# A change to a kernel

A Trainium2 kernel in raw Bass. Each change is traced through the code before it is run; then its result is given, and at the end why.

## The inputs

From the reference program:

~~~python
D_MODEL = 1024
BATCH = 1
SEQ = 256
DEPTH = 2
DEC_BATCH = 8
DEC_SEQ = 4
PAST_LEN = 2048
PAGE_SIZE = 128
N_A_LAYERS = DEPTH // 2
N_B_LAYERS = DEPTH - N_A_LAYERS
N_DENSE = (DEPTH + 1) // 2
N_MOE = DEPTH // 2
CONV_CH = D_MODEL
CONV_W = 31
HEAD_DIM = 64
N_HEADS = D_MODEL // HEAD_DIM
N_KV_HEADS = 4
GROUP = N_HEADS // N_KV_HEADS
WINDOW = 128
BLOCK = WINDOW
NUM_BUCKETS = 32
MAX_DISTANCE = 128
D_FF = 2816
N_EXPERTS = 8
TOP_K = 2
D_FF_EXPERT = 3584
EPS = 1e-6
kernel_name = 'yoco_conformer_swa_sink_moe_step'
_drawn_inputs = setup_inputs
def setup_inputs(seed: int = 0) -> dict:
    key = jax.random.key(seed)
    ks = iter(jax.random.split(key, 40))
    def nrm(shape, scale):
        return jax.random.normal(next(ks), shape, jnp.float32) * scale
    def gain(shape):
        return 1.0 + nrm(shape, 0.02)
    HD = N_HEADS * HEAD_DIM
    return {
        'x_prompt': nrm((BATCH, SEQ, D_MODEL), 1.0),
        'x_sample': nrm((DEC_BATCH, DEC_SEQ, D_MODEL), 1.0),
        'state_conv': nrm((N_A_LAYERS, DEC_BATCH, CONV_W - 1, CONV_CH), 0.5),
        'cache_k_win': nrm((DEC_BATCH, WINDOW, N_KV_HEADS, HEAD_DIM), 1.0),
        'cache_v_win': nrm((DEC_BATCH, WINDOW, N_KV_HEADS, HEAD_DIM), 1.0),
        'g_conv_norm': gain((N_A_LAYERS, D_MODEL)),
        'w_pw1': nrm((N_A_LAYERS, D_MODEL, 2 * CONV_CH), D_MODEL ** -0.5),
        'b_pw1': nrm((N_A_LAYERS, 2 * CONV_CH), 0.02),
        'w_dw': nrm((N_A_LAYERS, CONV_W, CONV_CH), CONV_W ** -0.5),
        'b_dw': nrm((N_A_LAYERS, CONV_CH), 0.02),
        'g_ln': gain((N_A_LAYERS, CONV_CH)),
        'b_ln': nrm((N_A_LAYERS, CONV_CH), 0.02),
        'w_pw2': nrm((N_A_LAYERS, CONV_CH, D_MODEL), CONV_CH ** -0.5),
        'b_pw2': nrm((N_A_LAYERS, D_MODEL), 0.02),
        'g_kv_norm': gain((D_MODEL,)),
        'w_kv': nrm((D_MODEL, 2 * N_KV_HEADS * HEAD_DIM), D_MODEL ** -0.5),
        'g_k_norm': gain((HEAD_DIM,)),
        'g_attn_norm': gain((N_B_LAYERS, D_MODEL)),
        'w_q': nrm((N_B_LAYERS, D_MODEL, HD), D_MODEL ** -0.5),
        'g_q_norm': gain((N_B_LAYERS, HEAD_DIM)),
        'sinks': nrm((N_B_LAYERS, N_HEADS), 1.0),
        'w_o': nrm((N_B_LAYERS, HD, D_MODEL), HD ** -0.5),
        'rel_bias': nrm((NUM_BUCKETS, N_HEADS), 0.5),
        'g_ffn_norm': gain((N_DENSE, D_MODEL)),
        'w_gate': nrm((N_DENSE, D_MODEL, D_FF), D_MODEL ** -0.5),
        'w_up': nrm((N_DENSE, D_MODEL, D_FF), D_MODEL ** -0.5),
        'w_down': nrm((N_DENSE, D_FF, D_MODEL), D_FF ** -0.5),
        'g_moe_norm': gain((N_MOE, D_MODEL)),
        'w_router': nrm((N_MOE, D_MODEL, N_EXPERTS), D_MODEL ** -0.5),
        'w_e_gate': nrm((N_MOE, N_EXPERTS, D_MODEL, D_FF_EXPERT), D_MODEL ** -0.5),
        'w_e_up': nrm((N_MOE, N_EXPERTS, D_MODEL, D_FF_EXPERT), D_MODEL ** -0.5),
        'w_e_down': nrm((N_MOE, N_EXPERTS, D_FF_EXPERT, D_MODEL), D_FF_EXPERT ** -0.5),
    }
def setup_inputs(seed=0):
    import zlib
    import numpy as np
    out = dict(_drawn_inputs(seed))
    spreads = {}
    factors = {'g_kv_norm': 8.09,
     'g_attn_norm': 27.073,
     'g_q_norm': 35.761,
     'sinks': 18.446,
     'g_ffn_norm': 3.633,
     'b_ln': 2.754,
     'g_moe_norm': 8.0}
    for name, (base, spread) in spreads.items():
        noise = np.random.default_rng([zlib.crc32(name.encode()), seed]).standard_normal(out[name].shape)
        drawn = base * np.exp(spread * noise) if base else spread * noise
        out[name] = __import__('jax').numpy.asarray(drawn.astype(out[name].dtype))
    for name, factor in factors.items():
        out[name] = (out[name] * factor).astype(out[name].dtype)
    return out
~~~

## The kernel

This version passes the check below. Parts that the changes do not touch are left out, as marked.

~~~python
from contextlib import ExitStack
import numpy as np
import concourse.bass as bass
from concourse import mybir
F32 = mybir.dt.float32
F32R = mybir.dt.float32r
I32 = mybir.dt.int32
ALU = mybir.AluOpType
ACT = mybir.ActivationFunctionType
AX = mybir.AxisListType
P = 128
D = 1024
KT_D = D // P
SEQ, NB, DS = 256, 8, 4
NS = NB * DS
T = SEQ + NS
TT = [(0, 128), (128, 128), (256, NS)]
CW = 31
HD, NH, NKV, GR = 64, 16, 4, 4
WIN = 128
FF, FE, NE, TOP_K = 2816, 3584, 8, 2
# ... lines 22 to 25 left out
UNIT = 2048
# ... lines 27 to 31 left out
RAW = 4
SLOTS = 128
PASSES = -(-T // SLOTS)
PLACE_AT = 4
GATHER_AT = 11
# ... lines 37 to 49 stand in the diff
U_GU = [U_PW2 + KT_D // 2, 0]
U_DOWN = [U_GU[0] + FH, 0]
U_GU[1] = U_DOWN[0] + DOWN_UNITS
U_DOWN[1] = U_GU[1] + FH
U_K = U_DOWN[1] + DOWN_UNITS
U_V = U_K + 1
U_Q = U_V + 1
U_O = U_Q + KT_D // 2
DENSE = U_O + KT_D // 2
DOWN_LAST = KT_D * FH - BPU * (DOWN_UNITS - 1)
# ... lines 60 to 66 stand in the diff
NVEC = _at
CON = {}
_at = 0
for _name, _n in (("ident", P), ("mean_d", P), ("mean_head", P), ("ones", P), ("before", P),
                  ("iota", SLOTS), ("own_new", 4 * NS), ("tie", NE * NE), ("eps", 1)):
    CON[_name] = (_at, _at + _n)
    _at += _n
NCON = _at
NREL = 33
RLEN = 384
def build(nc, io):
    with ExitStack() as ctx:
        def sb(name, shape, dt=F32, stack=ctx):
            return stack.enter_context(nc.sbuf_tensor(name, shape, dt))
        def sem(name):
            return ctx.enter_context(nc.semaphore(name))
        bank = [ctx.enter_context(nc.psum_tensor(f"bank{i}", [P, 512], F32)) for i in range(8)]
# ... lines 84 to 88 left out
        vec = sb("vec", [P, NVEC])
        con = sb("con", [P, NCON])
# ... lines 91 to 93 left out
        raw = sb("raw", [P, RAW, T])
        g_q8 = sb("g_q8", [P, 1])
        phases = [0]
        def phase(*tensors):
            phases[0] += 1
            with ExitStack() as stack:
                return [sb(f"{n}_{phases[0]}", s, dt, stack) for n, s, dt in tensors]
        conv_mem = phase(("H_hi", [P, KT_D, T], F32R), ("H_lo", [P, KT_D, T], F32R),
# ... lines 102 to 108 stand in the diff
            ("H_hi", [P, KT_D, T], F32R), ("H_lo", [P, KT_D, T], F32R), ("gate_f", [P, 2, T], F32),
            ("A_hi", [P, FH + 1, T], F32R), ("A_lo", [P, FH + 1, T], F32R))
        attn = [("H_hi", [P, KT_D, T], F32R), ("H_lo", [P, KT_D, T], F32R),
                ("Q", [P, KT_D, T], F32), ("K", [P, 2, T], F32), ("V", [P, 3, 256], F32),
                ("KC", [P, 2, NB, WIN + DS], F32), ("VC", [WIN, NB, 256], F32),
                ("small", [P, 2, 32], F32)]
        _, _, Q, K, V, KC, VC, small, G_hi, G_lo = phase(
            *attn, ("G_hi", [P, KT_D, T], F32R), ("G_lo", [P, KT_D, T], F32R))
        bias, S, pT, SS, bias_o = phase(
            *attn, ("bias", [P, 2, GR, 2 * P], F32), ("S", [P, 2, GR * 2 * P], F32),
# ... lines 119 to 124 stand in the diff
        r_tok = small[:, 1, 28:31]
        pTc = sq[:].rearrange("p a t -> p (a t)")[:, 0:512]
        pTn = stats[:].rearrange("p a t -> p (a t)")[0:NS, 0:512]
        moe = [("d_hi0", [P, UNIT], F32R), ("d_hi1", [P, UNIT], F32R),
               ("d_lo0", [P, UNIT], F32R), ("d_lo1", [P, UNIT], F32R),
# ... lines 130 to 145 left out
        def v(name, k=0, n=1):
            a = VEC[name][0] + k
            return vec[:, a:a + n]
        def c(name):
            return con[:, CON[name][0]:CON[name][1]]
        ident = c("ident")
        router = vec[:, VEC["router"][0]:VEC["router"][1]].rearrange("p (k e) -> p k e", k=KT_D)
        landed = [sem(f"landed{i}") for i in range(LAND)]
        hi_done = sem("hi_done")
        split = sem("split")
        used = sem("used")
        d_hi_done = sem("d_hi_done")
        d_split = sem("d_split")
        d_used = sem("d_used")
        in_vec, in_con, in_rel, in_state = (sem(n) for n in ("in_vec", "in_con", "in_rel", "in_state"))
        in_x = [sem(f"in_x{i}") for i in range(4)]
        sq_first = [sem("sq_first_even"), sem("sq_first_odd")]
        sq_ready, sq_summed, sd_ready, rr_ready = (sem(n) for n in
                                                   ("sq_ready", "sq_summed", "sd_ready", "rr_ready"))
        raw_ready, h_hi_ready = sem("raw_ready"), sem("h_hi_ready")
        h_ready = [sem("h_ready_even"), sem("h_ready_odd")]
# ... lines 167 to 173 stand in the diff
        pw2_done, x_conv = sem("pw2_done"), sem("x_conv")
        g_scaled, silu_ready, a_raw, a_hi_ready, a_ready = (
            sem(n) for n in ("g_scaled", "silu_ready", "a_raw", "a_hi_ready", "a_ready"))
        down_done, x_ffn = sem("down_done"), sem("x_ffn")
        kq_done, kq_sq, kq_ms, kq_sd, kq_ready = (
            sem(n) for n in ("kq_done", "kq_sq", "kq_ms", "kq_sd", "kq_ready"))
        v_done, v_ready, in_kc, in_vc = sem("v_done"), sem("v_ready"), sem("in_kc"), sem("in_vc")
        in_bias = [sem("in_bias0"), sem("in_bias1")]
        sc_done, s_ready, nm_ready, es_arg, p_ready, pn_ready = (
            sem(n) for n in ("sc_done", "s_ready", "nm_ready", "es_arg", "p_ready", "pn_ready"))
        pT_done, pT_ready, pv_done, o_hi_ready, o_ready = (
            sem(n) for n in ("pT_done", "pT_ready", "pv_done", "o_hi_ready", "o_ready"))
        kq_copied = sem("kq_copied")
        qz_zero, kq_scaled, rt_done, rt_ready = (sem(n) for n in ("qz_zero", "kq_scaled", "rt_done", "rt_ready"))
        qz_ready, kc_ready, in_bias_s = sem("qz_ready"), sem("kc_ready"), sem("in_bias_s")
        wo_done, x_attn = sem("wo_done"), sem("x_attn")
        hm_ready, lg_done, lg_ready, htok_done, htok_ready, ex_ready, sel_ready, pos_done, route_ready = (
            sem(n) for n in ("hm_ready", "lg_done", "lg_ready", "htok_done", "htok_ready", "ex_ready",
                             "sel_ready", "pos_done", "route_ready"))
        h_stored, rt_inverse, htok_scaled, rows_placed, rows_ready, gates_ready, xt_ready, oe_hi_ready, zero_made, pick_zero, zero_stored, rows_seen, gate_kept = (
            sem(n) for n in ("h_stored", "rt_inverse", "htok_scaled", "rows_placed", "rows_ready", "gates_ready",
                             "xt_ready", "oe_hi_ready", "zero_made", "pick_zero",
                             "zero_stored", "rows_seen", "gate_kept"))
        P_ready, gathered, xe_hi_ready, xe_ready, PT_done, PT_ready = (
            sem(n) for n in ("P_ready", "gathered", "xe_hi_ready", "xe_ready", "PT_done", "PT_ready"))
        esilu_ready, he_ready, heT_done, heT_hi_ready, heT_ready = (
            sem(n) for n in ("esilu_ready", "he_ready", "heT_done", "heT_hi_ready", "heT_ready"))
        oe_ready, oe_lo_ready, y_done, y_added, y_placed, y_free, y_loaded, back_ready = (
            sem(n) for n in ("oe_ready", "oe_lo_ready", "y_done", "y_added", "y_placed", "y_free", "y_loaded", "back_ready"))
        stored, conv_stored, kv_stored = sem("stored"), sem("conv_stored"), sem("kv_stored")
# ... lines 204 to 208 left out
        OUT_STEPS = [i for i, _step in enumerate(STEPS) if _step is None or _step[0] % 2 == 1]
# ... lines 210 to 230 left out
        def _(sp):
            for i in range(4):
                sp.dma_start(X[:, 2 * i:2 * i + 2, :], io["x"][:, 2 * i:2 * i + 2, :]).then_inc(in_x[i], 16)
            for n in range(DENSE):
                if n >= LAND:
                    sp.wait_ge(split, n - LAND + 1)
                cols = UNIT
                if n in (U_DOWN[0] + DOWN_UNITS - 1, U_DOWN[1] + DOWN_UNITS - 1):
                    cols = DOWN_LAST * P
                sp.dma_start(land[n % LAND][:, 0:cols], io["w_dense"][n, :, 0:cols]).then_inc(landed[n % LAND], 16)
# ... lines 241 to 260 left out
            for a in range(0, KT_D, 2):
                sp.wait_ge(y_added, KT_D + a + 2)
                sp.dma_start(io["y"][:, a:a + 2, :], X[:, a:a + 2, :]).then_inc(stored, 16)
# ... lines 264 to 267 left out
        def _(pe):
# ... lines 269 to 289 left out
            def keep_busy(out, n):
                for _ in range(n):
                    pe.matmul(out[:, 0:256], ident, con[:, 0:256], start=True, stop=True)
            pe.wait_ge(up_zero, 1)
            for _ in range(5):
                pe.matmul(bank[5][0:30, 0:240], Up[:, 0, 0:30], Up[:, :, 0:30],
                          start=True, stop=True)
            pe.wait_ge(in_con, 16)
            for k in range(KT_D):
                mean_part(0, k)
            keep_busy(bank[5], 12)
            def conv(m):
                if m == 0:
# ... lines 303 to 317 stand in the diff
                    pe.wait_ge(u_ready, j - 1)
                for half in range(2):
                    out = bank[2 * (j % 2) + half][:, 0:T]
                    for k in range(KT_D):
                        if j == 0 and half == 0:
                            wait_h(0, k)
                        last = mm3(out, wblock(U_PW1 + j, KT_D * half + k), H(k), k == 0, k == KT_D - 1)
                last.then_inc(used, 1)
                if j == 0:
                    pe.wait_ge(in_rel, 32)
# ... lines 328 to 334 stand in the diff
                if k in DVE_CHANNELS:
                    pe.wait_ge(c_ready, DVE_CHANNELS.index(k) + 1)
                else:
                    pe.wait_ge(cp_ready, PE_CHANNELS.index(k) + 1)
                last = pe.matmul(MEAN[:, 0:T], c("mean_d"), C[:, k, :], start=(k == by_end[0]), stop=(k == by_end[-1]))
# ... lines 340 to 343 left out
            for d in range(KT_D):
# ... lines 345 to 353 left out
                if d % 2:
                    pe.wait_ge(pw2_done, d + 1)
                    pe.sem_inc(used, 1)
# ... lines 357 to 360 left out
            for half in range(2):
                for i in range(FH):
                    f = FH * half + i
                    n = U_GU[half] + i
# ... lines 365 to 374 left out
                for d in range(KT_D):
                    if KT_D * half + d >= 2:
                        pe.wait_ge(x_ffn, KT_D * half + d - 1)
# ... lines 378 to 389 left out
                    if blk == BPU - 1 or d == KT_D - 1:
                        pe.wait_ge(down_done, KT_D * half + d + 1)
                        pe.sem_inc(used, 1)
# ... lines 393 to 404 left out
            pe.sem_inc(used, 1)
# ... lines 406 to 422 left out
            pe.sem_inc(used, 1)
# ... lines 424 to 427 left out
            for t in range(KT_D):
# ... lines 429 to 439 left out
                if t % 2:
                    pe.wait_ge(kq_done, 2 + t + 1)
                    pe.sem_inc(used, 1)
# ... lines 443 to 445 left out
            def scores(s):
# ... lines 447 to 450 left out
                if STEPS[s] is None:
                    pe.wait_ge(qz_ready, 1)
                    for b in range(NB):
                        pair, half = divmod(b, 2)
# ... lines 455 to 466 left out
                rows = slice(HD * i, HD * i + HD)
# ... lines 468 to 530 left out
            def route_sums(k):
# ... lines 532 to 543 left out
                if k == KT_D - 1:
                    pe.matmul(STAT[:, 0:32], ident, pick[:, 0, 0:32], start=False, stop=True).then_inc(lg_done, 1)
# ... lines 546 to 553 left out
            for d in range(KT_D):
# ... lines 555 to 561 left out
                if d % 2:
                    pe.wait_ge(wo_done, d + 1)
                    pe.sem_inc(used, 1)
# ... lines 565 to 568 left out
            pe.sem_inc(d_used, 2)
# ... lines 570 to 634 left out
            pe.sem_inc(oe_ready, 2)
# ... lines 636 to 690 left out
        def _(act):
            act.dma_start(con[:], io["con"]).then_inc(in_con, 16)
            act.dma_start(vec[:], io["vec"]).then_inc(in_vec, 16)
            n_hi = 0
            def hi_to(m):
                nonlocal n_hi
                while n_hi < min(m, DENSE):
# ... lines 698 to 701 left out
                    cols = DOWN_LAST * P if n in (U_DOWN[0] + DOWN_UNITS - 1, U_DOWN[1] + DOWN_UNITS - 1) else UNIT
                    act.copy(w_hi[n % RING][:, 0:cols], land[n % LAND][:, 0:cols]).then_inc(hi_done, 1)
# ... lines 704 to 708 left out
            def root(q):
                act.wait_ge(sq_summed, KT_D * (q + 1))
                act.activation(sd[:], STAT[:, 0:T], ACT.Sqrt, bias=c("eps")).then_inc(sd_ready, 1)
            def h_hi(a, k, dst):
                m = h_number(a, k)
                act.wait_ge(raw_ready, m + 1)
                act.copy(dst[:, k, :], raw[:, m % RAW, :]).then_inc(h_hi_ready, 1)
# ... lines 716 to 719 left out
                act.activation(sq[:, 0, :], X[:, k, :], ACT.Square).then_inc(sq_first[0], 1)
            act.wait_ge(in_con, 16)
            root(0)
            hi_to(1)
# ... lines 724 to 740 stand in the diff
            for j in range(KT_D):
                hi_to(j + RING)
                act.wait_ge(used, U_PW1 + j + 1)
                if j >= 2:
# ... lines 745 to 759 stand in the diff
            root(1)
            for k in range(KT_D):
                m = KT_D + k
                act.wait_ge(ln_ready, k + 1)
                act.wait_ge(h_ready[m % 2], m // 2 - 1)
                act.activation(raw[:, m % RAW, :], C[:, k, :], ACT.Silu, bias=v("b_ln", k)).then_inc(raw_ready, 1)
# ... lines 766 to 777 left out
            for half in range(2):
                for i in range(FH):
                    f = FH * half + i
                    hi_to(U_GU[half] + i + RING)
# ... lines 782 to 784 left out
                    if half == 1:
                        act.wait_ge(down_done, KT_D)
                    act.copy(A_hi[:, f % (FH + 1), :], raw[:, f % RAW, :]).then_inc(a_hi_ready, 1)
                for d in range(KT_D):
                    hi_to(U_DOWN[half] + min(DOWN_UNITS, FH * d // BPU) + RING)
                    if half == 1:
# ... lines 791 to 797 left out
            act.dma_start(KC[:], io["kc"]).then_inc(in_kc, 16)
            act.dma_start(VC[:], io["vc"]).then_inc(in_vc, 16)
# ... lines 800 to 809 left out
            def head_root(i):
# ... lines 811 to 813 left out
                act.activation(raw[:, 2 + i % 2, :], bank[4 + i % 2][:, 0:T], ACT.Sqrt, bias=c("eps")).then_inc(kq_sd, 1)
# ... lines 815 to 839 left out
            for n in range(2):
                act.dma_start(bias[:, n], toeplitz(GR * n, GR, P, P - 1, 2 * P)).then_inc(in_bias[n], 16)
            head_root(2 + KT_D - 1)
            def exps(s):
# ... lines 844 to 853 left out
                if STEPS[s] in ((0, 1), (1, 1)):
                    n = STEPS[s][0]
                    act.wait_ge(s_ready, s + 1)
                    act.dma_start(bias[:, n], toeplitz(GR * (n + 2), GR, P, P - 1, 2 * P)).then_inc(in_bias[n], 16)
            def o_hi(s):
                act.wait_ge(pv_done, s + 1)
                if STEPS[s] is None:
                    for ng in range(2):
                        for i in range(2):
                            rows = slice(HD * i, HD * i + HD)
# ... lines 864 to 872 left out
            for s in range(len(STEPS)):
# ... lines 874 to 887 left out
                if s == 0:
                    act.wait_ge(kq_ready, 2 + KT_D)
                    per_head = P * RLEN
                    for two in range(2):
                        for dst, first, cols in ((bias_c, P - 1, WIN), (bias_n, 2 * P - 1, DS)):
                            act.dma_start(dst[64 * two:64 * two + 64, :],
                                          bass.AP(tensor=io["rel_rows"].tensor, offset=first,
                                                  ap=[[per_head, NH], [RLEN - 1, DS], [1, cols]])).then_inc(in_bias_s, 16)
# ... lines 896 to 906 left out
            def h_tok(h):
# ... lines 908 to 912 left out
                for i, (t0, nt) in enumerate(TT):
                    if h == 0:
                        act.copy(H_tok[0:nt, i, 0:512], bank[4 + i][0:nt, :]).then_inc(htok_ready, 1)
                    else:
                        act.activation(H_tok[0:nt, i, 512:1024], bank[4 + i][0:nt, :], ACT.Identity,
                                       scale=rt[0:nt, i:i + 1]).then_inc(htok_ready, 1)
# ... lines 919 to 926 left out
            act.activation(rt[:], STAT[:, 0:3], ACT.Sqrt, bias=c("eps")).then_inc(sd_ready, 1)
# ... lines 928 to 948 left out
            with act.Fori(0, n_trips) as trip:
# ... lines 950 to 978 left out
                with act.If(trip < n_trips - 1):
# ... lines 980 to 982 left out
                    act.activation(oe[:, 0:512], bank[2][:, :], ACT.Identity, scale=slot_gate[:, 0:1]).then_inc(oe_ready, 1)
# ... lines 984 to 987 left out
            for h in range(2):
                act.activation(oe_hi[:, 512 * h:512 * h + 512], bank[2 + h][:, :], ACT.Identity,
                               scale=slot_gate[:, 0:1]).then_inc(oe_hi_ready, 1)
        @block.vector
        def _(dve):
# ... lines 993 to 998 left out
            def lo_to(m):
                nonlocal n_lo
                while n_lo < min(m, DENSE):
                    n = n_lo
                    cols = DOWN_LAST * P if n in (U_DOWN[0] + DOWN_UNITS - 1, U_DOWN[1] + DOWN_UNITS - 1) else UNIT
                    dve.wait_ge(hi_done, n + 1)
                    dve.tensor_tensor(w_lo[n % RING][:, 0:cols], land[n % LAND][:, 0:cols],
                                      w_hi[n % RING][:, 0:cols].bitcast(F32), ALU.subtract).then_inc(split, 1)
# ... lines 1007 to 1016 left out
            def gained(a, gain, k):
                m = h_number(a, k)
                dve.wait_ge(h_ready[m % 2], m // 2 - 1)
                dve.tensor_scalar(raw[:, m % RAW, :], X[:, k, :], v(gain, k), None, ALU.mult).then_inc(raw_ready, 1)
            dve.memset(Up[:, :, 0:CW - 1], 0.0).then_inc(up_zero, 1)
# ... lines 1022 to 1043 left out
            def tap(j, w):
                acc = odd[:] if w % 2 else C[:, j, 0:SEQ]
                x = Up[:, j, w:w + SEQ]
                if w == 0:
                    dve.wait_ge(u_ready, j + 1)
                    ins = dve.tensor_scalar(acc, x, w_dw[:, j, w:w + 1], v("b_dw", j), ALU.mult, ALU.add)
                elif w == 1:
                    if j > 0:
                        dve.wait_ge(c_ready, DVE_CHANNELS.index(j))
# ... lines 1053 to 1060 left out
                if w == CW - 1:
                    dve.wait_ge(dve_seq, count[0])
                    dve.tensor_tensor(C[:, j, 0:SEQ], C[:, j, 0:SEQ], odd[:], ALU.add).then_inc(c_ready, 1)
            def sample_conv(j):
# ... lines 1065 to 1068 left out
                dve.wait_ge(u_ready, j + 1)
# ... lines 1070 to 1072 left out
                dve.tensor_scalar(out, out, v("b_dw", j), None, ALU.add).then_inc(cs_ready, 1)
            taps = [(j, w) for j in DVE_CHANNELS for w in range(CW)]
            dve.wait_ge(in_state, 16)
            dve.wait_ge(in_dw, 16)
            for j in range(KT_D):
# ... lines 1078 to 1084 left out
                dve.scalar_tensor_tensor(out=Up[:, j, CW - 1:CW - 1 + SEQ], in0=bank[2 * (j % 2)][:, 0:SEQ],
                                         scalar=v("b_a", j), in1=gate_s[:, j % 2, 0:SEQ],
                                         op0=ALU.add, op1=ALU.mult).then_inc(u_ready, 1)
                if j == 1:
                    dve.wait_ge(rel_sum, 1)
                    dve.tensor_copy(rb[:], bank[5][0:NH, 0:RLEN]).then_inc(rb_ready, 1)
# ... lines 1091 to 1099 left out
            dve.wait_ge(c_ready, len(DVE_CHANNELS))
            dve.wait_ge(cs_ready, KT_D)
            dve.wait_ge(cp_ready, len(PE_CHANNELS))
            for k in range(KT_D):
                dve.tensor_tensor(C[:, k, :], C[:, k, :], MEAN[:, 0:T], ALU.subtract).then_inc(xc_ready, 1)
# ... lines 1105 to 1108 left out
                dve.scalar_tensor_tensor(out=C[:, k, :], in0=C[:, k, :], scalar=v("g_ln", k), in1=rr[:],
                                         op0=ALU.mult, op1=ALU.mult).then_inc(ln_ready, 1)
# ... lines 1111 to 1114 left out
                dve.scalar_tensor_tensor(out=X[:, d, :], in0=bank[d % 4][:, 0:T], scalar=v("b_pw2", d),
                                         in1=X[:, d, :], op0=ALU.add, op1=ALU.add).then_inc(x_conv, 1)
# ... lines 1117 to 1125 left out
            for half in range(2):
                for i in range(FH):
                    f = FH * half + i
                    dve.wait_ge(used, U_GU[half] + i + 1)
# ... lines 1130 to 1143 left out
                for d in range(KT_D):
                    lo_to(U_DOWN[half] + min(DOWN_UNITS, FH * d // BPU) + RING)
                    dve.wait_ge(down_done, KT_D * half + d + 1)
                    if KT_D * half + d >= 1:
                        dve.wait_ge(x_ffn, KT_D * half + d)
# ... lines 1149 to 1175 left out
            dve.tensor_copy(KC[:, :, :, WIN:WIN + DS],
                            K[:, :, SEQ:T].rearrange("p n (b t) -> p n b t", b=NB)).then_inc(kc_ready, 1)
# ... lines 1178 to 1181 left out
            def soft_args(s):
                sm = small[:, s % 2, :]
                dve.wait_ge(sc_done, s + 1)
                if STEPS[s] is None:
                    dve.wait_ge(in_bias_s, 64)
                    own = c("own_new").rearrange("p (a b t) -> p a b t", a=4, b=NB)
# ... lines 1188 to 1232 left out
            def o_lo(s):
                dve.wait_ge(o_hi_ready, OUT_STEPS.index(s) + 1)
                if STEPS[s] is None:
                    for ng in range(2):
                        for i in range(2):
                            rows = slice(HD * i, HD * i + HD)
# ... lines 1239 to 1268 left out
            seq(dve.tensor_reduce(top[:, 13:14], c("before"), AX.X, ALU.add))
# ... lines 1270 to 1272 left out
            for d in range(KT_D):
# ... lines 1274 to 1276 left out
                dve.tensor_scalar(Hm[:, d, :], X[:, d, :], v("g_moe", d), None, ALU.mult).then_inc(hm_ready, 1)
                if d % 2 and d < KT_D - 1:
                    expert_lo(0, *FIRST_UNITS[d // 2])
            LG, SEL, EX, DIFF, TMP, COMB = (lg[:, i] for i in range(6))
# ... lines 1281 to 1289 left out
            other = LG.unsqueeze(2).to_broadcast([P, 3, NE, NE])
# ... lines 1291 to 1413 left out
        def _(pool):
            def h_lo_even(a, tiles, hi, lo):
                for k in tiles:
                    pool.wait_ge(h_hi_ready, h_number(a, k) + 1)
                    pool.tensor_tensor(lo[:, k, :], raw[:, h_number(a, k) % RAW, :], hi[:, k, :].bitcast(F32),
                                       ALU.subtract).then_inc(h_ready[0], 1)
            pool.dma_start(w_dw[:], io["w_dw"]).then_inc(in_dw, 16)
            pool.dma_start(relb[:], io["relb"]).then_inc(in_rel, 16)
# ... lines 1422 to 1433 stand in the diff
            h_lo_even(1, range(0, KT_D, 2), H_hi, H_lo)
            h_lo_even(2, range(0, KT_D, 2), G_hi, G_lo)
            for f in range(FT):
                pool.wait_ge(a_hi_ready, f + 1)
                pool.tensor_tensor(A_lo[:, f % (FH + 1), :], raw[:, f % RAW, :],
                                   A_hi[:, f % (FH + 1), :].bitcast(F32), ALU.subtract).then_inc(a_ready, 1)
            h_lo_even(3, range(KT_D), H_hi, H_lo)
            pool.dma_start(io["v_s"][:, 0:WIN - DS, :].rearrange("b s n -> s b n"), io["vc"][DS:WIN, :, :]).then_inc(kv_stored, 16)
            pool.wait_ge(rr_ready, 4)
            for i in range(2 + KT_D):
                dst = K[:, i, :] if i < 2 else Q[:, i - 2, :]
                pool.wait_ge(kq_copied, i + 1)
                pool.tensor_tensor(dst, dst, rr[:], ALU.mult).then_inc(kq_scaled, 1)
# ... lines 1447 to 1449 left out
            for ng in range(2):
                for i in range(2):
                    rows = slice(HD * i, HD * i + HD)
                    a = (2 * ng + i) * GR * DS
                    last = pool.tensor_copy(QZ[rows, ng, :, a:a + GR * DS].rearrange("p b (g t) -> p b g t", g=GR),
                                            sample_rows(Q, rows, ng).rearrange("p g b t -> p b g t"))
# ... lines 1456 to 1458 left out
            pool.dma_start(io["k_p"], K[:, :, P:2 * P]).then_inc(kv_stored, 16)
            pool.dma_start(io["k_s"], KC[:]).then_inc(kv_stored, 16)
            pool.dma_start(io["v_p"], V[:, 1, :]).then_inc(kv_stored, 16)
            pool.dma_start(bass.AP(tensor=io["v_s"].tensor, offset=(WIN - DS) * 256,
                                   ap=[[WIN * 256, NB], [256, DS], [1, 256]]), V[0:NS, 2, :]).then_inc(kv_stored, 16)
            def gather_rows(trip):
                pool.wait_ge(rows_ready, trip + 1)
                pool.sem_inc(rows_seen, 1)
                pool.indirect_dma_start(xt[:], None, h_rows[:, :],
                                        bass.IndirectOffsetOnAxis(ap=slot_row[:, 0:1], axis=0)).then_inc(xt_ready, 16)
            pool.sem_inc(d_split, 2)
# ... lines 1470 to 1484 left out
            def add_rows(trip):
                pool.wait_ge(oe_ready, trip * 2 + 4)
                pool.wait_ge(back_ready, trip + 1)
                pool.sem_inc(rows_seen, 1)
# ... lines 1489 to 1491 left out
                pool.sem_inc(y_free, 1)
            pool.sem_inc(y_free, 1)
# ... lines 1494 to 1498 left out
def _t5_bucket(dist):
    n = np.maximum(dist, 0)
    exact = 16
    large = exact + (np.log(np.maximum(n, 1) / exact) / np.log(128 / exact) * (32 - exact)).astype(np.int32)
    return np.where(n < exact, n, np.minimum(large, 31)).astype(np.int32)
def _constants():
    con = np.zeros((P, NCON), np.float32)
    def put(name, a):
        lo, hi = CON[name]
        con[:, lo:hi] = a
    part = np.arange(P)
    put("ident", np.eye(P))
# ... lines 1511 to 1514 left out
    put("iota", np.arange(SLOTS)[None, :])
    pair, seq_of_col = np.arange(4)[None, :, None], (np.arange(NS) // DS)[None, None, :]
    own = (2 * pair + (part // 64)[:, None, None]) == seq_of_col
    put("own_new", np.where(own, 0.0, MASKED).reshape(P, 4 * NS))
    put("tie", (np.arange(NE)[None, :] < np.arange(NE)[:, None]).reshape(1, -1))
    put("eps", EPS)
    dist = 255 - np.arange(RLEN)
    valid = (dist >= 0) & (dist < WIN)
    buckets = np.zeros((NREL, RLEN), np.float32)
    buckets[_t5_bucket(dist)[valid], np.arange(RLEN)[valid]] = 1.0
    buckets[NREL - 1] = np.where(valid, 0.0, MASKED)
    return con, buckets
def _blocks(w):
    r, n = w.shape
    return w.reshape(r // P, P, n // P, P).transpose(0, 2, 1, 3)
def _layout(i):
    f = {k: np.asarray(a) for k, a in i.items()}
    ch = lambda a: a.reshape(KT_D, P).T
    x = np.concatenate([f["x_prompt"].reshape(SEQ, D), f["x_sample"].reshape(NS, D)])
# ... lines 1534 to 1540 stand in the diff
        "sink_row": np.tile(np.repeat(f["sinks"][0], DS), 2)[:, None],
        "sinks": np.tile(f["sinks"][0][None, :], (P, 1)),
        "router": f["w_router"][0].reshape(KT_D, P, NE).transpose(1, 0, 2).reshape(P, -1),
    }
    vec = np.concatenate([parts[n] for n in VEC], axis=1)
    heads = [GR * (2 * ng + i) + g for ng in range(2) for g in range(GR) for i in range(2)]
    perm = np.concatenate([np.arange(HD) + HD * h for h in heads])
# ... lines 1548 to 1553 left out
    unit = lambda b: b.reshape(BPU, P, P).transpose(1, 0, 2).reshape(P, UNIT)
    units = [unit(np.concatenate([pw1[:, j], pw1[:, KT_D + j]])) for j in range(KT_D)]
    two = lambda w: [unit(np.concatenate([w[:, 2 * d], w[:, 2 * d + 1]])) for d in range(w.shape[1] // 2)]
    units += two(pw2)
    for half in range(2):
        fs = range(FH * half, FH * half + FH)
        units += [unit(np.concatenate([wg[:, t], wu[:, t]])) for t in fs]
        b = np.concatenate([wdn[FH * half:FH * half + FH, d] for d in range(KT_D)])
        b = np.concatenate([b, np.zeros((DOWN_UNITS * BPU - len(b), P, P), np.float32)])
        units += [unit(b[BPU * u:BPU * u + BPU]) for u in range(DOWN_UNITS)]
    units += two(wk)
    units += [wv.reshape(KT_D, P, 256).transpose(1, 0, 2).reshape(P, UNIT)]
    units += two(wq) + two(wo)
    w_expert = np.empty((NE, NCH, 3, P, UNIT), np.float32)
    gu = np.stack([f["w_e_gate"][0], f["w_e_up"][0]], axis=2)
    gu = gu.reshape(NE, 2, 4, P, 2, NCH, CH)
    w_expert[:, :, 0:2] = gu.transpose(0, 5, 1, 3, 2, 4, 6).reshape(NE, NCH, 2, P, UNIT)
    dn = f["w_e_down"][0].reshape(NE, NCH, 2, P, D)
    w_expert[:, :, 2] = dn.transpose(0, 1, 3, 2, 4).reshape(NE, NCH, P, UNIT)
    state = np.zeros((P, KT_D, NB, DS + CW - 1), np.float32)
    state[..., :CW - 1] = f["state_conv"][0].reshape(NB, CW - 1, KT_D, P).transpose(3, 2, 0, 1)
    kc = np.zeros((P, 2, NB, WIN + DS), np.float32)
    kc[..., :WIN] = f["cache_k_win"].reshape(NB, WIN, 2, P).transpose(3, 2, 0, 1)
    vc = f["cache_v_win"].reshape(NB, WIN, 256).transpose(1, 0, 2)
# ... lines 1578 to 1584 stand in the diff
def kernel(**inputs):
    import concourse.bacc as bacc
    from concourse.bass_utils import run_bass_kernel_spmd
    nc = bacc.Bacc("TRN2", target_bir_lowering=False, num_devices=1)
    arrays = {f"in_{n}": np.ascontiguousarray(a) for n, a in _layout(inputs).items()}
    io = {n[3:]: nc.dram_tensor(n, list(a.shape), F32, kind="ExternalInput").ap() for n, a in arrays.items()}
    for n, shape in OUTS.items():
        io[n] = nc.dram_tensor(f"out_{n}", shape, F32, kind="ExternalOutput").ap()
    io["rel_rows"] = nc.dram_tensor("rel_rows", [NH * P * RLEN], F32, kind="Internal").ap()
    build(nc, io)
    r = run_bass_kernel_spmd(nc, [arrays], core_ids=[0]).results[0]
    o = {n: np.asarray(r[f"out_{n}"]) for n in OUTS}
    y = o["y"].transpose(2, 1, 0).reshape(T, D)
    chan = lambda a: np.moveaxis(a, (0, 1), (-1, -2)).reshape(*a.shape[2:], -1)
    k_p = chan(o["k_p"]).reshape(1, WIN, NKV, HD)
    k_s = chan(o["k_s"])[:, DS:].reshape(NB, WIN, NKV, HD)
    return (y[:SEQ].reshape(1, SEQ, D), y[SEQ:].reshape(NB, DS, D),
            chan(o["conv_p"]).reshape(1, 1, CW - 1, D), chan(o["conv_s"])[:, DS:].reshape(1, NB, CW - 1, D),
            k_p, k_s, o["v_p"].reshape(1, WIN, NKV, HD), o["v_s"].reshape(NB, WIN, NKV, HD))
~~~

## The check

Each version is built for the chip and then run in the instruction-level simulator with its race detector on. The run must end, and the outputs must be finite and agree with the reference within bounds. A version can fail by a data race, a semaphore race, a deadlock, NaN or inf, wrong values, a read of memory that it has not written, or a refusal by the build. The simulator fills memory that was never written with NaN and refuses most reads of bytes that still belong to an earlier tile.

## Change 1, to the kernel above

~~~diff
--- before.py
+++ after.py
@@ -37,13 +37,15 @@
 SUMS_AT = 5
 PICKS_AT = 9
 NOT_HERE = 4096.0
-DVE_CHANNELS = [0, 2, 4, 6]
-PE_CHANNELS = [1, 3, 5, 7]
-CONV_BEHIND = {3: 0, 5: 1, 7: 2}
-TAPS_BEHIND = [9, 3, 3, 33, 3, 33, 3]
-TAPS = 8
+DVE_CHANNELS = [0, 2, 5]
+PE_CHANNELS = [1, 3, 4, 6, 7]
+CONV_BEHIND = {3: 0, 5: 1, 6: 2, 7: 3}
+TAPS_BEHIND = [8, 2, 2, 24, 2, 24, 24]
+PAIRS = (CW + 1) // 2
+PARTS = 4
+PER_PART = 2 * PAIRS // PARTS
+COPIED = SEQ + CW - 2
 FILL = 5
-GROUPS = [range(a, min(a + TAPS, CW)) for a in range(0, CW, TAPS)]
 DOWN_UNITS = -(-KT_D * FH // BPU)
 U_PW1 = 0
 U_PW2 = U_PW1 + KT_D
@@ -60,7 +62,7 @@
 VEC = {}
 _at = 0
 for _name, _n in (("g_conv", 8), ("b_a", 8), ("b_g", 8), ("b_dw", 8), ("g_ln", 8), ("b_ln", 8),
-                  ("b_pw2", 8), ("g_ffn", 8), ("g_kv", 8), ("g_attn", 8), ("g_moe", 8),
+                  ("b_dw_other", 8), ("b_pw2", 8), ("g_ffn", 8), ("g_kv", 8), ("g_attn", 8), ("g_moe", 8),
                   ("g_k", 1), ("g_q", 1), ("sink_row", 1), ("sinks", NH), ("router", 8 * NE)):
     VEC[_name] = (_at, _at + _n)
     _at += _n
@@ -102,7 +104,7 @@
                          ("gate_s", [P, 2, T], F32), ("Up", [P, KT_D, SEQ + CW - 1], F32),
                          ("Us", [P, KT_D, NB, DS + CW - 1], F32), ("C", [P, KT_D, T], F32),
                          ("win", [P, NB, DS, CW], F32), ("odd", [P, SEQ], F32), ("w_dw", [P, KT_D, CW], F32),
-                         ("diag", [P, len(GROUPS), TAPS, P], F32), ("relb", [NREL, NH], F32),
+                         ("diag", [P, PARTS, PER_PART, P], F32), ("relb", [NREL, NH], F32),
                          ("buckets", [NREL, RLEN], F32), ("rb", [NH, RLEN], F32))
         H_hi, H_lo, gate_s, Up, Us, C, win, odd, w_dw, diag, relb, buckets, rb = conv_mem
         _, _, gate_f, A_hi, A_lo = phase(
@@ -119,6 +121,7 @@
             ("pT", [P, 2, 512], F32), ("SS", [P, 4, WIN + NS], F32), ("bias_o", [P, 4, NB, DS], F32))[8:]
         P3 = phase(("H_hi", [P, KT_D, T], F32R), ("heads_done", [P, GR, T], F32), ("P3", [P, GR, T], F32))[2]
         raw_flat = raw[:].rearrange("p a t -> p (a t)")
+        phases_of = [[raw[:, 2 * i + half, 0:COPIED] for half in range(2)] for i in range(2)]
         QZ = raw_flat[:, 0:16 * 64].rearrange("p (n b r) -> p n b r", n=2, b=NB)
         bias_c = raw_flat[:, 1024:1024 + WIN]
         bias_n = small[:, 0, 28:28 + DS]
@@ -167,7 +170,8 @@
         dve_seq = sem("dve_seq")
         rel_sum, rb_ready, rb_stored = sem("rel_sum"), sem("rb_ready"), sem("rb_stored")
         sig_ready, u_ready, up_zero = sem("sig_ready"), sem("u_ready"), sem("up_zero")
-        diag_ready, diag_used, cv_done, cp_ready = (sem(n) for n in ("diag_ready", "diag_used", "cv_done", "cp_ready"))
+        in_diag = [sem(f"in_diag{q}") for q in range(PARTS)]
+        diag_used, cp_ready, u_copied = (sem(n) for n in ("diag_used", "cp_ready", "u_copied"))
         in_dw, cs_ready = (sem(n) for n in ("in_dw", "cs_ready"))
         c_ready, mean_ready, xc_ready, ln_ready = (
             sem(n) for n in ("c_ready", "mean_ready", "xc_ready", "ln_ready"))
@@ -303,15 +307,16 @@
                     pe.wait_ge(rb_ready, 1)
                 if m >= 2:
                     pe.wait_ge(cp_ready, m - 1)
-                pe.wait_ge(u_ready, PE_CHANNELS[m] + 1)
-                for g, taps in enumerate(GROUPS):
-                    pe.wait_ge(diag_ready, CW * m + taps[-1] + 1)
-                    for w in taps:
-                        last = pe.matmul(bank[4 + m % 2][:, 0:SEQ], diag[:, g, w - taps[0], :],
-                                         Up[:, PE_CHANNELS[m], w:w + SEQ], start=(w == 0), stop=(w == CW - 1))
+                pe.wait_ge(u_copied, 64 * (m + 1))
+                for q in range(PARTS):
+                    half = q // 2
+                    pe.wait_ge(in_diag[q], 16 * (m + 1))
+                    for i in range(PER_PART):
+                        pair = PER_PART * (q % 2) + i
+                        last = pe.matmul(bank[4 + m % 2][:, P * half:P * half + P], diag[:, q, i, :],
+                                         phases_of[m % 2][half][:, 2 * pair:2 * pair + SEQ - 1:2],
+                                         start=(pair == 0), stop=(pair == PAIRS - 1))
                     last.then_inc(diag_used, 1)
-                pe.wait_ge(diag_used, len(GROUPS) * (m + 1))
-                pe.sem_inc(cv_done, 1)
             for j in range(KT_D):
                 pe.wait_ge(split, U_PW1 + j + 1)
                 if j >= 2:
@@ -328,7 +333,7 @@
                     pe.matmul(bank[5][0:NH, 0:RLEN], relb[:, :], buckets[:, :], start=True, stop=True).then_inc(rel_sum, 1)
                 if j in CONV_BEHIND:
                     conv(CONV_BEHIND[j])
-            conv(3)
+            conv(4)
             pe.wait_ge(cs_ready, KT_D)
             by_end = [0, 2, 1, 3, 4, 5, 6, 7]
             for k in by_end:
@@ -724,17 +729,16 @@
             for k in range(KT_D):
                 h_hi(0, k, H_hi)
             hi_to(RING)
-            def diagonals(m, g):
-                if m >= 1:
-                    act.wait_ge(diag_used, len(GROUPS) * (m - 1) + g + 1)
-                for w in GROUPS[g]:
-                    act.activation(diag[:, g, w - GROUPS[g][0], :], ident, ACT.Identity,
-                                   scale=w_dw[:, PE_CHANNELS[m], w:w + 1]).then_inc(diag_ready, 1)
             def conv_out(m):
-                act.wait_ge(cv_done, m + 1)
-                act.activation(C[:, PE_CHANNELS[m], 0:SEQ], bank[4 + m % 2][:, 0:SEQ], ACT.Identity,
-                               bias=v("b_dw", PE_CHANNELS[m])).then_inc(cp_ready, 1)
-            act.wait_ge(in_dw, 16)
+                act.wait_ge(diag_used, PARTS * (m + 1))
+                ch = PE_CHANNELS[m]
+                for half in range(2):
+                    own, other = (slice(64 * h, 64 * h + 64) for h in (half, 1 - half))
+                    out = bank[4 + m % 2][:, P * half:P * half + P]
+                    act.activation(C[own, ch, 0:SEQ:2], out[own, :], ACT.Identity, bias=v("b_dw", ch)[own, :])
+                    last = act.activation(C[own, ch, 1:SEQ:2], out[other, :], ACT.Identity,
+                                          bias=v("b_dw_other", ch)[other, :])
+                last.then_inc(cp_ready, 1)
             act.wait_ge(h_ready[0], KT_D // 2)
             act.wait_ge(h_ready[1], KT_D // 2)
             act.wait_ge(in_vec, 16)
@@ -745,15 +749,10 @@
                     act.wait_ge(u_ready, j - 1)
                 act.activation(gate_s[:, j % 2, :], bank[2 * (j % 2) + 1][:, 0:T], ACT.Sigmoid,
                                bias=v("b_g", j)).then_inc(sig_ready, 1)
-                if j < 2:
-                    diagonals(0, 2 * j)
-                    diagonals(0, 2 * j + 1)
                 if j in CONV_BEHIND:
-                    for g in range(len(GROUPS)):
-                        diagonals(CONV_BEHIND[j] + 1, g)
                     conv_out(CONV_BEHIND[j])
             hi_to(U_PW2 + RING)
-            conv_out(3)
+            conv_out(4)
             for k in range(KT_D):
                 act.wait_ge(xc_ready, k + 1)
                 square(1, C, k)
@@ -1422,12 +1421,36 @@
             pool.dma_start(buckets[:], io["buckets"]).then_inc(in_rel, 16)
             pool.wait_ge(landed[0], 16)
             pool.dma_start(Us[:], io["state"]).then_inc(in_state, 16)
+            def load_diagonals(m):
+                for q in range(PARTS):
+                    if m >= 1:
+                        pool.wait_ge(diag_used, PARTS * (m - 1) + q + 1)
+                    pool.dma_start(diag[:, q], io["diag"][m, :, q]).then_inc(in_diag[q], 16)
+            def copy_phases(m):
+                pool.wait_ge(u_ready, PE_CHANNELS[m] + 1)
+                if m >= 2:
+                    pool.wait_ge(diag_used, PARTS * (m - 1))
+                for half in range(2):
+                    own, other = (slice(64 * h, 64 * h + 64) for h in (half, 1 - half))
+                    dst = phases_of[m % 2][half]
+                    pool.dma_start(dst[own, :], Up[own, PE_CHANNELS[m], 0:COPIED]).then_inc(u_copied, 16)
+                    pool.dma_start(dst[other, :], Up[own, PE_CHANNELS[m], 1:COPIED + 1]).then_inc(u_copied, 16)
+            load_diagonals(0)
             h_lo_even(0, range(0, KT_D, 2), H_hi, H_lo)
             pool.wait_ge(rb_ready, 1)
             per_head = P * RLEN
             pool.dma_start(bass.AP(tensor=io["rel_rows"].tensor, offset=0,
                                    ap=[[per_head, NH], [RLEN, P], [1, RLEN]]),
                            rb[:].unsqueeze(1).to_broadcast([NH, P, RLEN])).then_inc(rb_stored, 16)
+            copy_phases(0)
+            copy_phases(1)
+            load_diagonals(1)
+            copy_phases(2)
+            load_diagonals(2)
+            copy_phases(3)
+            load_diagonals(3)
+            copy_phases(4)
+            load_diagonals(4)
             pool.wait_ge(u_ready, KT_D)
             pool.dma_start(io["conv_p"], Up[:, :, SEQ:SEQ + CW - 1]).then_inc(conv_stored, 16)
             pool.dma_start(io["conv_s"], Us[:]).then_inc(conv_stored, 16)
@@ -1534,7 +1557,7 @@
     x = x.reshape(T, KT_D, P).transpose(2, 1, 0)
     parts = {
         "g_conv": ch(f["g_conv_norm"]), "b_a": ch(f["b_pw1"][0, :D]), "b_g": ch(f["b_pw1"][0, D:]),
-        "b_dw": ch(f["b_dw"]), "g_ln": ch(f["g_ln"]), "b_ln": ch(f["b_ln"]), "b_pw2": ch(f["b_pw2"]),
+        "b_dw": ch(f["b_dw"]), "b_dw_other": np.roll(ch(f["b_dw"]), 64, axis=0), "g_ln": ch(f["g_ln"]), "b_ln": ch(f["b_ln"]), "b_pw2": ch(f["b_pw2"]),
         "g_ffn": ch(f["g_ffn_norm"]), "g_kv": ch(f["g_kv_norm"]), "g_attn": ch(f["g_attn_norm"]),
         "g_moe": ch(f["g_moe_norm"]), "g_k": np.tile(f["g_k_norm"], 2)[:, None],
         "g_q": np.tile(f["g_q_norm"][0], 2)[:, None],
@@ -1578,7 +1601,19 @@
     con, buckets = _constants()
     relb = np.concatenate([f["rel_bias"], np.ones((1, NH), np.float32)])
     w_dw = f["w_dw"][0].reshape(CW, KT_D, P).transpose(2, 1, 0)
-    return dict(x=x, vec=vec, w_dw=w_dw, con=con, relb=relb, buckets=buckets, state=state, kc=kc, vc=vc,
+    taps = np.zeros((KT_D, P, CW + 2), np.float32)
+    taps[:, :, 1:CW + 1] = w_dw.transpose(1, 0, 2)
+    c64 = np.arange(64)
+    diag = np.zeros((KT_D, P, 2, PAIRS, P), np.float32)
+    for half in range(2):
+        own, other = 64 * half + c64, 64 * (1 - half) + c64
+        even = taps[:, own, 1:CW + 1:2].transpose(1, 0, 2)
+        odd = taps[:, own, 2:CW + 2:2].transpose(1, 0, 2)
+        behind = taps[:, own, 0:CW:2].transpose(1, 0, 2)
+        for rows, cols, w in ((own, own, even), (other, own, odd), (own, other, behind), (other, other, even)):
+            diag[:, rows, half, :, cols] = w
+    diag = diag[PE_CHANNELS].reshape(len(PE_CHANNELS), P, PARTS, PER_PART, P)
+    return dict(x=x, vec=vec, w_dw=w_dw, diag=diag, con=con, relb=relb, buckets=buckets, state=state, kc=kc, vc=vc,
                 w_dense=np.stack(units), w_expert=w_expert.reshape(NE, UPE, P, UNIT))
 OUTS = {"y": [P, KT_D, T], "conv_p": [P, KT_D, CW - 1], "conv_s": [P, KT_D, NB, DS + CW - 1],
         "k_p": [P, 2, WIN], "k_s": [P, 2, NB, WIN + DS], "v_p": [WIN, 256], "v_s": [NB, WIN, 256]}
~~~

### Trace

1. The diff, hunk by hunk.
 - Constants: `PE_CHANNELS` grows to five, `DVE_CHANNELS` shrinks to three; `PAIRS`=16, `PARTS`=4, `PER_PART`=8, `COPIED`=285.
 - `VEC`: eight new columns, `b_dw_other`.
 - `diag`: [P, 4, 8, P], formerly [P, 4, 8, P] by `GROUPS`.
 - `phases_of`: views of the four `raw` slots.
 - Semaphores: `in_diag[0..3]`, `u_copied` come; `diag_ready`, `cv_done` go.
 - TensorE `conv`: two column halves of bank 4 or 5, waits on `u_copied` and `in_diag`. Then `conv(4)` at the end.
 - ScalarE: `diagonals` goes; `conv_out` has four activations.
 - GpSimd: `load_diagonals`, `copy_phases` and their calls.
 - Host: `b_dw_other`, `diag` arrays.

2. Are the taps right? `phases` row own at u holds Up[u], row other holds Up[u+1]. The moving slice for pair p gives column 2p+2t. Own output column (time 2t): own row needs tap 2p, which is `even`; other row needs 2p+1, which is `odd`, with taps[32]=0 at p=15. Other output column (time 2t+1): own row needs 2p-1, which is `behind`, with taps[0]=0 at p=0; other row needs 2p, `even`. All four agree.

3. Do the shapes fit? For p=15 the slice is 30:285:2, 128 values, last index 284 < 285. `1:COPIED + 1` ends at 286, the width of `Up`. On the host, the indexed assignment has index arrays split by slices, so its target is (64, 8, 16); each `w` is (64, 8, 16) after the transpose. The reshape turns 2×16 into 4×8, so q=2·half+part, as `half = q // 2` and `q % 2` read it.

4. Is the bias placed right? `np.roll` by 64 puts b_dw of own on partition other, and the second activation reads `b_dw_other` on `other`, the partitions of its PSUM input. `out[other]` is the 2t+1 half, written to `C[own, ch, 1:SEQ:2]`. The starts are 0 and 64. Values agree.

5. Does the second half's `start=True` spoil the first half in one bank? The Trainium skill's PSUM page says that flag clears written-bits, not data. Half 0 has had its last accumulation (pair 15) before half 1 starts, so its sums stand.

6. Bank reuse: m=2 waits `cp_ready` ≥ 1, m=3 ≥ 2, m=4 ≥ 3, so each bank's previous `conv_out` has finished. `conv_out(m)` waits `diag_used` ≥ 4(m+1), increments attached to the matmuls. The removed `cv_done` was only a relay of that count. The Vector wait is `len(PE_CHANNELS)`=5, met by five `cp_ready` increments.

7. Is `raw` free when the copies write it? `copy_phases(0)` waits `u_ready` ≥ 2, which needs TensorE to have consumed all of H, hence both `h_ready` counts, hence the raw reads of the split. On the far side, the Silu writes into `raw` follow `conv_out(4)` on ScalarE, which waits `diag_used` ≥ 20. Slot reuse: `copy_phases(2)` waits `diag_used` ≥ 4, (3) ≥ 8, (4) ≥ 12. These close.

8. `diag` loads: for m=1, part q waits `diag_used` ≥ q+1, so conv(0) has read that part, and TensorE had already waited `in_diag[q]` ≥ 16. Only one load per `in_diag[q]` is outstanding at a time, so 16(m+1) is unambiguous. The first read by TensorE follows that wait. The removed ScalarE `in_dw` wait went with the only `w_dw` read there; Vector keeps its own.

9. Can the queues lock? GpSimd waits `rb_ready` (Vector at j=1), then `u_ready` 2, then 4. conv(0) sits behind j=3 on TensorE; Vector's u for j=3 needs only ScalarE's sigmoid, which precedes `conv_out(0)`. `load_diagonals(1)` waits for conv(0), whose copies and loads were issued earlier. Later: conv(2) behind j=6 needs channel 4 (`u_ready` 5); conv(3) behind j=7 needs channel 6 (7); conv(4) needs 8. No cycle. `TAPS_BEHIND` totals 86 against 93 taps; formerly 87 against 124, so a remainder existed before too, its lines left out.

10. Space: `diag` keeps 4·8·128 floats; `vec` grows by 32 bytes per partition. Small.

11. Now `u_copied`. Each `copy_phases` issues four DMAs, each `.then_inc(u_copied, 16)`, so 64 per m. TensorE does `pe.wait_ge(u_copied, 64 * (m + 1))`. Can increments of m=1 meet the wait for 64? GpSimd runs `copy_phases(0)` then `copy_phases(1)` directly. The second waits only `u_ready` ≥ 4; the `m >= 2` guard skips `diag_used`. `u_ready` 4 comes from Vector after j=3's matmuls, and j=3 needs nothing of the copies. So no line makes m=0's DMAs land before m=1's are issued: eight DMAs may be in flight on one semaphore.

12. The DMA page of the Trainium skill says up to 16 DMA engines finish independently, nothing orders them across engines, and with two DMAs in flight sharing a semaphore a wait for the first one's total can pass on the second's early completions. For example 60 from m=0 plus 4 from m=1 reaches 64 while parts of `phases_of[0]` are not yet written. conv(0) then reads bytes still being filled.

13. Does a later trip repeat it? `copy_phases(2)` waits `diag_used` ≥ 4, which proves only the 64 wait. m=1's copies may still be in flight while m=2's add to the same count, and TensorE's wait for 128 is ambiguous likewise. The same holds for 192 and 256. By contrast, `in_rel` (32) and `in_bias_s` (64) are awaited at their full totals, and `in_x`, `landed`, `in_bias` use one semaphore per slot.

14. Weighing: arithmetic, shapes, banks, `diag` loads and waits of every engine hold. The one fault is `u_copied`, shared by DMAs of consecutive m with intermediate thresholds, first met at the wait for 64 when `copy_phases(1)` can already be out. The memory race is its consequence; the semaphore itself is the first thing a detector can object to. The forecast is a semaphore race.

Verdict before the run: it fails with a semaphore race (chance of passing: 12 in 100).

### Result

The version failed with a semaphore race.

~~~text
SemaphoreRace: PE (I-1151) waits for semaphore $143 u_copied >= 64, which can be met by Pool (I-8389) (incremented it to 16), Pool (I-8390) (incremented it to 32), Pool (I-8391) (incremented it to 48), Pool (I-8392) (incremented it to 64) and also by Pool (I-8394) (incremented it to 80), Pool (I-8395) (incremented it to 96), Pool (I-8396) (incremented it to 112), Pool (I-8397) (incremented it to 128): on hardware the wait may pass after either.
~~~

## Trying a fix

Step 11 finds it: the first four Pool increments, 16 to 64, belong to `copy_phases(0)`, and the next four, 80 to 128, to `copy_phases(1)`. Nothing orders the second four after PE's wait for `u_copied >= 64`. Each half of `phases_of` needs its own semaphore.

~~~diff
--- before.py
+++ after.py
@@ -172,5 +172,6 @@
         sig_ready, u_ready, up_zero = sem("sig_ready"), sem("u_ready"), sem("up_zero")
         in_diag = [sem(f"in_diag{q}") for q in range(PARTS)]
-        diag_used, cp_ready, u_copied = (sem(n) for n in ("diag_used", "cp_ready", "u_copied"))
+        diag_used, cp_ready = (sem(n) for n in ("diag_used", "cp_ready"))
+        u_copied = [sem("u_copied_even"), sem("u_copied_odd")]
         in_dw, cs_ready = (sem(n) for n in ("in_dw", "cs_ready"))
         c_ready, mean_ready, xc_ready, ln_ready = (
@@ -308,5 +309,5 @@
                 if m >= 2:
                     pe.wait_ge(cp_ready, m - 1)
-                pe.wait_ge(u_copied, 64 * (m + 1))
+                pe.wait_ge(u_copied[m % 2], 64 * (m // 2 + 1))
                 for q in range(PARTS):
                     half = q // 2
@@ -1434,6 +1435,6 @@
                     own, other = (slice(64 * h, 64 * h + 64) for h in (half, 1 - half))
                     dst = phases_of[m % 2][half]
-                    pool.dma_start(dst[own, :], Up[own, PE_CHANNELS[m], 0:COPIED]).then_inc(u_copied, 16)
-                    pool.dma_start(dst[other, :], Up[own, PE_CHANNELS[m], 1:COPIED + 1]).then_inc(u_copied, 16)
+                    pool.dma_start(dst[own, :], Up[own, PE_CHANNELS[m], 0:COPIED]).then_inc(u_copied[m % 2], 16)
+                    pool.dma_start(dst[other, :], Up[own, PE_CHANNELS[m], 1:COPIED + 1]).then_inc(u_copied[m % 2], 16)
             load_diagonals(0)
             h_lo_even(0, range(0, KT_D, 2), H_hi, H_lo)
~~~

The next copies on a semaphore are those of m + 2, and they wait for `diag_used` ≥ 4(m + 1), which conv(m) reaches only after its own `u_copied` wait. The even waits are 64, 128, 192 and the odd ones 64, 128, so each counts every increment issued before it. One more semaphore is taken and no engine gains a wait. What remains is a second fault, hidden so far, in left-out lines or in the strided PSUM and `C` accesses. Chance of passing: 85 in 100.

The patched version passed the check.

The patched version passed, though it was not run on a chip. The pass confirms that `u_copied`, split by `m % 2`, is free of the race, and it shows no second fault in the simulator. It does not prove any single hunk alone. The patch cures the fault and adds no wait: `copy_phases(1)` may still be in flight beside `copy_phases(0)`. It takes one more semaphore.

## Why change 1 failed

The rule is on the Trainium skill's DMA page: a DMA's 16 increments come from engines that finish independently, so two DMAs in flight must not share a semaphore when a partial total is awaited. Between two DMAs, an increment that a wait does not count is safe only when it is ordered after the wait or after the increments counted; here it was neither.

Before the change, conv read `Up` directly behind `u_ready`, and no DMA stood between.

A run of the failing version on a chip could go wrong: that page records stale reads from such sharing. Conv(0) could read unfinished `phases_of[0]`.

The trace in hindsight. Steps 11 and 12 decided it, and both hold. Recounted: the `TAPS_BEHIND` sums 86 and 87, against 93 and 124 taps; the `u_ready` thresholds 2, 4, 5, 7 and 8; the `diag_used` thresholds 4, 8 and 12. Step 13's further ambiguous waits at 128, 192 and 256 follow from the code, but the message shows only 64; the patched version's split removes them too. Step 9 rested partly on left-out lines for the remaining taps. The patched version keeps the arithmetic, the `diag` loads and the queue order of steps 2 to 9, so its pass settles those doubts for the simulator.

To carry over. When DMAs for successive buffers count on one semaphore with rising thresholds, check whether the next buffer's increments are ordered after the wait for the previous buffer's total, or after the increments that this wait counts. If they are ordered after neither, the wait is ambiguous: add one of the two orders, or give each in-flight slot its own semaphore.
